# A change to a kernel

A Trainium2 kernel in raw Bass. Each change is traced through the code before it is run; then its result is given, and at the end why.

## The inputs

From the reference program:

~~~python
D_MODEL = 1024
BATCH = 1
SEQ = 512
DEPTH = 2
PLE_DIM = 256
N_EVEN = (DEPTH + 1) // 2
N_ODD = DEPTH // 2
DA_HEADS = 4
DA_HEAD_DIM = 64
DA_V_DIM = 2 * DA_HEAD_DIM
DA_QK_WIDTH = DA_HEADS * 2 * DA_HEAD_DIM
DA_WIDTH = DA_HEADS * DA_V_DIM
HG_HEADS = 4
HG_KDIM = 128
HG_VDIM = 128
HG_KWIDTH = HG_HEADS * HG_KDIM
HG_WIDTH = HG_HEADS * HG_VDIM
HG_CHUNK = 64
DL_HEADS = 16
DL_HEAD_DIM = D_MODEL // DL_HEADS
DL_PAIRS = ((128, 1), (512, 4), (2048, 16))
FFN_DIM = 4 * D_MODEL
ROPE_THETA = 500000.0
ROT_DIM = 64 // 4
ALPHA = (2 * DEPTH) ** 0.25
BETA = (8 * DEPTH) ** -0.25
LN_EPS = 1e-5
Q_BLOCK = 128
DEPTH_2 = 1
GRID_W = 64
N_MEM = 256
EPS = 1e-6
ATT_HEADS = 8
ATT_KV_HEADS = 2
ATT_HEAD_DIM = 64
ATT_WIDTH = ATT_HEADS * ATT_HEAD_DIM
KV_WIDTH = ATT_KV_HEADS * ATT_HEAD_DIM
ROPE_THETA_2 = 10000.0
SGU_GROUPS = 4
SGU_WIDTH = 512
SGU_GROUP_CH = SGU_WIDTH // SGU_GROUPS
SGU_CHUNK = 128
IN_COLS = ATT_WIDTH + 2 * KV_WIDTH + 2 * SGU_WIDTH + 2 * D_MODEL
TOP_K = 2
def setup_inputs(seed=0):
    out = dict(first_inputs(seed))
    for name, value in second_inputs(seed + 1).items():
        if name != "x":
            out[name + "_2"] = value
    return out
def setup_inputs(seed=0):
    import zlib
    import numpy as np
    out = dict(_drawn_inputs(seed))
    spreads = {}
    factors = {'da_lambda': 7.727,
     'da_subln_g': 7.756,
     'hg_lb_logits': 8.0,
     'hg_norm_g': 7.515,
     'ple_norm_g': 3.038,
     'g_q_2': 8.0,
     'g_k_2': 5.934,
     'sgu_ln_b_2': 5.336,
     'g_cross_2': 3.749,
     'g_mem_2': 2.675,
     'b_rg_2': 35.388,
     'b_re_2': 39.403}
    for name, (base, spread) in spreads.items():
        noise = np.random.default_rng([zlib.crc32(name.encode()), seed]).standard_normal(out[name].shape)
        drawn = base * np.exp(spread * noise) if base else spread * noise
        out[name] = __import__('jax').numpy.asarray(drawn.astype(out[name].dtype))
    for name, factor in factors.items():
        out[name] = (out[name] * factor).astype(out[name].dtype)
    return out
~~~

## The kernel

This version passes the check below. Parts that the changes do not touch are left out, as marked.

~~~python
import itertools
import numpy as np
import concourse.bass as bass
from concourse import mybir
from contextlib import ExitStack
F32 = mybir.dt.float32
F32R = mybir.dt.float32r
U32 = mybir.dt.uint32
ACT = mybir.ActivationFunctionType
ALU = mybir.AluOpType
AX = mybir.AxisListType
P = 128
S = 512
NT = S // P
D = 1024
DEPTH = 2
FFN = 4 * D
# ... lines 18 to 20 left out
N_MEM = 256
N_EXPERTS = 16
D_EXPERT = 512
HALF = 512
# ... lines 25 to 31 left out
C_CAUSAL = C_IDENT + P
# ... lines 33 to 84 left out
        self.after = None
        self.release = "bank_free"
        self.set0 = None
        self.banked = False
        self.chunks = [chunk0 + kc * j for j in range(len(srcs))]
class Plan:
    def __init__(self):
        self.groups, self.n_pieces, self.n_banks, self.done, self.freed = [], 0, 0, [], []
        self.before = []
    def place(self, body, trips=1):
        dn, db = sum(len(g.srcs) for g in body), sum(g.banks for g in body)
        first = True
        for _ in range(trips):
# ... lines 98 to 109 left out
            first = False
# ... lines 111 to 122 left out
class Steps:
    def __init__(self, eng, sem):
        self.eng, self.sem, self.n, self.i, self.stride = eng, sem, 0, None, 0
    def mark(self, ins):
        self.n += 1
        ins.then_inc(self.sem, 1)
        return self.n
    def wait(self, n=None):
        self.eng.wait_ge(self.sem, at(self.n if n is None else n, self.stride, self.i))
# ... lines 132 to 139 left out
def bass_two_blocks(nc, t, consts, route_consts, tokens, slot_y, out):
    ctx = ExitStack()
    with ctx:
# ... lines 143 to 145 left out
        def sem(name):
            if name not in sems:
                sems[name] = ctx.enter_context(nc.semaphore(name.replace(".", "_")))
            return sems[name]
# ... lines 150 to 157 left out
        XT, HT = (xt_h, xt_l), (ht_h, ht_l)
# ... lines 159 to 189 left out
        banks = ctx.enter_context(nc.psum_tensor("bank", [P, 8, HALF], F32))
        bank = [banks[:, b, :] for b in range(8)]
# ... lines 192 to 206 left out
        hg_g = small[:, o_hgg:o_hgg + P]
# ... lines 208 to 227 left out
        plan = Plan()
# ... lines 229 to 234 left out
        m0_hf, m0_hq, m0_hi, m0_hg = plan.place([
            Group("hf", pieces(w_in0, 2048), "feat", XT), Group("hq", pieces(w_in0, 1536), "feat", XT),
            tok("hi", w_in0, 2560), tok("hg", w_in0, 3072)])
        m0_q, m0_k, m0_v = plan.place([tok("q0", w_in0, 0), tok("k0", w_in0, 512), tok("v0", w_in0, 1024)])
# ... lines 239 to 242 left out
        HID = 8
        NQ = FFN // (HID * P)
# ... lines 245 to 256 left out
        def tail_groups(layer, w_out, hid0):
            outp = plan.place([tok("out0", w_out, 0), tok("out1", w_out, HALF)])
            wp = t["ple_w_proj"][layer]
            proj = plan.place([tok("proj0", wp, 0, lhs=HT), tok("proj1", wp, HALF, lhs=HT)])
            for g in proj:
                g.release, g.set0, g.banked = "freed_by_act", outp[1].set0, True
            ffn = ffn_groups(layer, hid0)
            wg = t["ple_w_gate"][layer]
            gate = plan.place([tok("gate0", wg, 0), tok("gate1", wg, HALF)])
            return outp, ffn, proj, gate
# ... lines 267 to 271 left out
        tail1 = tail_groups(1, t["od_w_out"][0], NQ * HID)
        tail1[0][0].set0, tail1[0][1].set0 = 0, 4
        for g in tail1[2]:
            g.set0 = tail1[0][1].set0
        m2_q, m2_kv = plan.place([tok("q2", w_in2, 0),
                                  Group("kv2", pieces(w_in2, 512, 256, 4), "tok", XT, kc=4, width=256)])
        m2_sv, m2_su = plan.place([tok("sv", w_in2, 1280), tok("su", w_in2, 768)])
# ... lines 279 to 282 left out
        for g in (m2_sv, m2_su, *m2_gates):
            g.release = "freed_by_act"
        for g in (m2_sv, m2_su, m2_gates[0]):
            g.set0, g.banked = m2_q.set0, True
        SIDE = m2_kv.set0
        ckv = t["w_ckv_2"][0]
        c_k, c_v, c_q = plan.place([Group("ck", pieces(ckv, 0), "feat", HT, toks=N_MEM),
                                    tok("cv", ckv, HALF, lhs=HT, banks=2),
                                    Group("cq", pieces(t["w_cq_2"][0], 0), "feat", XT)])
        c_q.release = c_k.release = "freed_by_act"
        c_k.set0 = c_q.set0 = m2_out[1].set0
# ... lines 294 to 299 stand in the diff
            g = Group(kind, [lambda e, j=j: w[e, j] for j in range(4)], "slot", None, banks=len(banks))
            g.bank = banks
            return g
        def tile_groups():
            return [slot_group("gate", wg, (0,)), slot_group("up", wu, (1,)), slot_group("down", wd, (3, 4))]
# ... lines 305 to 312 left out
        def used(n, i, dn, trips=2):
            name, base = plan.done[n]
            if i is None:
# ... lines 316 to 320 left out
        def freed(g, i):
            if i is None:
                return plan.freed[plan.before[g.g]]
            name, nxt = plan.freed[g.g - 2 + g.dg]
            name2, after = plan.freed[g.g - 2 + 2 * g.dg]
# ... lines 326 to 345 left out
        HI, HG = area(6144, NT, HALF), area(8192, NT, HALF)
# ... lines 347 to 352 left out
        q_stage, k_stage, d_v = (spare[:, 2048 * k:2048 * (k + 1)].rearrange("p (t d) -> p t d", t=NT) for k in range(3))
# ... lines 354 to 362 left out
        XN = area(0, NT, D)
# ... lines 364 to 371 left out
        c_ot, c_probs, c_pt, MEM = area(0, 2, NT, P), area(1024, 3, 2, S), area(8192, 2, 2, S), area(10240, 2, D)
# ... lines 373 to 391 left out
        un = Count()
        for name, k in (("diff", 16), ("dilated", 32), ("gqa", 16), ("cross", 8)):
            un.add(name, k)
        ot = Count()
# ... lines 396 to 410 left out
        diff_steps = [Step(pair(d_qt, d_kt, h, i, (i + 1) * P, h), (i + 1) * P, strip(C_CAUSAL, i),
# ... lines 412 to 420 left out
        cross_steps = [Step([(c_qt[:, h, toks_of(i + c)], c_kt[:, h, :]) for c in range(2)], N_MEM, None,
# ... lines 422 to 471 left out
        def _(sp):
# ... lines 473 to 488 left out
            def tail(groups):
                outp, ffn, proj, gate = groups
# ... lines 491 to 523 left out
            sp.wait_ge(sem("bank_full"), c_v.b + c_v.banks)
# ... lines 525 to 544 left out
        def _(pool):
# ... lines 546 to 561 left out
            def tail(layer, mixer):
                pool.wait_ge(sem("at_out"), un.start[mixer])
# ... lines 564 to 577 left out
            pool.wait_ge(sem("src_ready"), src.start["m2"] + NT)
# ... lines 579 to 581 left out
            pool.wait_ge(sem("ot_lo"), ot.start["cross"])
            load(MEM, t["mem_2"][0].rearrange("(t p) d -> p t d", p=P), "mem_in")
            pool.wait_ge(sem("ot_lo"), ot.start["cross"] + 4)
# ... lines 585 to 607 left out
        def _(act):
# ... lines 609 to 633 left out
            def attention(name, steps, probs, pt, ot_dst=None, extra=None):
                s0, n = un.start[name], len(steps)
                per = n // ot_chunks.get(name, 1)
                def exps(k):
                    w = steps[k]
                    if k >= 4:
                        act.wait_ge(sem("at_out"), s0 + k - 3)
                    if w.mask is None and k >= 3:
                        act.wait_ge(sem("at_trans"), s0 + k - 2)
                    for c in range(2):
                        p = probs[:, k % 3, c, 0:w.keys]
                        act.wait_ge(sem("at_max"), 2 * (s0 + k) + c + 1)
                        nc.scalar.activation(p, p if w.mask is not None else bank[2 * (k % 2) + c][:, 0:w.keys], ACT.Exp,
                                             scale=1.0 if w.mask is None else -1.0, bias=neg_max[:, k % 4, c:c + 1],
                                             accum_out=row_sum[:, k % 4, c:c + 1]).then_inc(sem("at_prob"), 1)
                def copy_pt(k):
                    w = steps[k]
                    act.wait_ge(sem("at_trans"), s0 + k + 1)
                    if k >= 2:
                        act.wait_ge(sem("at_values"), s0 + k - 1)
                    nc.scalar.copy(pt[:, k % 2, :, 0:w.keys], banks[:, T_BANK:T_BANK + 2, 0:w.keys])\
                        .then_inc(sem("at_ptcopy"), 1)
                def out_chunk(hp):
                    act.wait_ge(sem("ot_done"), hp + 1)
                    nc.scalar.copy(ot_dst[0][:, hp, :], bank[O_BANK][:, :]).then_inc(sem("ot_hi"), 1)
                for k in range(n + OT_LAG + 1):
                    if TRANS <= k < n + TRANS:
                        copy_pt(k - TRANS)
                    if k < n:
                        exps(k)
                    if ot_dst is not None and k >= OT_LAG and (k - OT_LAG) % per == per - 1:
                        out_chunk((k - OT_LAG) // per)
                    if extra:
                        extra(k)
            def pairs(name, steps, probs, pt, work):
                s0, n, h0, o0 = un.start[name], len(steps), pair_start[name], ot.start[name]
                def exps(k):
# ... lines 671 to 675 left out
                    for c in range(2):
                        p = probs[:, k % 3, c, 0:w.keys]
                        act.wait_ge(sem("at_max"), 2 * (s0 + k) + c + 1)
                        nc.scalar.activation(p, p if w.mask is not None else bank[2 * (k % 2) + c][:, 0:w.keys], ACT.Exp,
                                             scale=1.0 if w.mask is None else -1.0, bias=neg_max[:, k % 4, c:c + 1],
                                             accum_out=sums[:, k % 8, c:c + 1]).then_inc(sem("at_prob"), 1)
                for k in range(n + OT_LAG):
# ... lines 683 to 691 left out
                    if k >= 7 and k % 4 == 3:
                        hp = (k - 7) // 4
                        act.wait_ge(sem("at_out"), s0 + 4 * hp + 4)
# ... lines 695 to 712 left out
            def square_sums(name, src_v, tiles, waits, junk=JUNK, c=0):
# ... lines 714 to 719 left out
            def tail(layer, groups):
                outp, ffn, proj, gate = groups
# ... lines 722 to 731 left out
                    act.wait_ge(sem("bank_full"), g.b + i + 1)
                    nc.scalar.copy(E_[:, i, k * HALF:(k + 1) * HALF], bank[g.set0 + i][:, :])\
                        .then_inc(sem("freed_by_act"), 1)
# ... lines 735 to 759 left out
                square_sums(f"e{layer}", E_, NT, lambda i: [(sem("freed_by_act"), plan.freed[proj[1].g][1] - 3 + i)], c=8)
# ... lines 761 to 766 left out
                        act.wait_ge(sem("bank_full"), at(g.b + m + 1, g.db, i))
# ... lines 768 to 784 left out
                    act.wait_ge(sem("bank_full"), g.b + i + 1)
# ... lines 786 to 811 left out
                def last_sigmoid(i):
                    sigmoid(1, i)
                    if layer:
                        square_tile("m2", X[:, i, :], i, (sem("x2"), i + 1))
# ... lines 816 to 820 left out
                if layer:
                    square_tile("m2", X[:, 2, :], 2, (sem("x2"), 3))
# ... lines 823 to 841 left out
            for h in range(4):
                act.wait_ge(sem("bank_full"), m0_hf.b + h + 1)
                nc.scalar.activation(SGF[:, h, :], bank[m0_hf.set0 + h][:, :], ACT.Sigmoid).then_inc(sem("freed_by_act"), 1)
            split_for(m0_hq)
            for h in range(4):
                act.wait_ge(sem("bank_full"), m0_hq.b + h + 1)
                nc.scalar.activation(SGQ[:, h, :], bank[m0_hq.set0 + h][:, :], ACT.Sigmoid).then_inc(sem("hg.sq"), 1)
# ... lines 849 to 858 left out
            def take(g, dst):
                for i in range(NT):
                    act.wait_ge(sem("bank_full"), g.b + i + 1)
                    nc.scalar.copy(dst[:, i, :], bank[g.set0 + i][:, :]).then_inc(sem("freed_by_act"), 1)
# ... lines 863 to 865 left out
            for i in range(NT):
                act.wait_ge(sem("bank_full"), m0_hg.b + i + 1)
                nc.scalar.activation(SGG[:, i, :], bank[m0_hg.set0 + i][:, :], ACT.Sigmoid).then_inc(sem("hg.sg"), 1)
# ... lines 869 to 905 left out
                    act.wait_ge(sem("bank_full"), g.b + i + 1)
                    nc.scalar.activation(dst[:, i, :], bank[g.set0 + i][:, :], ACT.Gelu_apprx_tanh)\
                        .then_inc(sem("freed_by_act"), 1)
# ... lines 909 to 912 left out
                    act.wait_ge(sem("bank_full"), g.b + i + 1)
                    nc.scalar.activation(dst[:, i, :], bank[g.set0 + i][:, :], ACT.Sigmoid)\
                        .then_inc(sem("freed_by_act"), 1)
# ... lines 916 to 954 left out
            def cross_square(i):
                square_tile("cross", X[:, i, :], i, (sem("bank_free"), plan.freed[m2_out[1].g][1] - 3 + i))
# ... lines 957 to 960 left out
            hi_tile("cross", 0)
# ... lines 962 to 964 left out
            hi_tile("cross", 1)
# ... lines 966 to 968 left out
            hi_tile("cross", 2)
            split(n + 5, None, 0)
            hi_tile("cross", 3)
# ... lines 972 to 975 left out
                    act.wait_ge(sem("bank_full"), g.b + m + 1)
                    nc.scalar.activation(dst[:, m, :], bank[g.set0 + m][:, 0:n], ACT.Copy, scale=scale)\
                        .then_inc(sem("freed_by_act"), 1)
# ... lines 979 to 989 left out
            for i in range(NT):
                square_tile("moe", X[:, i, :], i, (sem("bank_free"), plan.freed[c_o[1].g][1] - 3 + i), moe_junk[:, :])
# ... lines 992 to 1011 left out
                act.wait_ge(sem("bank_full"), at(g.b + half + 1, g.db, i))
# ... lines 1013 to 1026 left out
                act.wait_ge(sem("bank_full"), at(gate.b + 1, gate.db, i))
# ... lines 1028 to 1059 left out
        def _(dve):
# ... lines 1061 to 1080 left out
                dve.wait_ge(sem("bank_full"), at(g.b + k + 1, g.db, i))
# ... lines 1082 to 1088 left out
            def evacuate(g, dst, cols=slice(0, HALF)):
                for i in range(g.banks):
                    V.tensor_copy(dst[:, i, cols], full(g, i)[:, 0:g.width]).then_inc(sem("bank_free"), 1)
# ... lines 1092 to 1122 left out
            def tile_stats(name, g_k, i):
                dve.wait_ge(sem("bank_free"), plan.freed[g_k][1] - 3 + i)
# ... lines 1125 to 1157 left out
            def rope_heads(g, stage, tmp0, last):
# ... lines 1159 to 1161 left out
                dve.wait_ge(sem("bank_free"), plan.freed[g.g][1])
# ... lines 1163 to 1180 left out
            def attention(name, steps, probs, finish, ot_dst=None, extra=None):
                s0, n = un.start[name], len(steps)
                per = n // ot_chunks.get(name, 1)
                def output(k):
                    dve.wait_ge(sem("at_values"), s0 + k + 1)
                    own.do(V.reciprocal(inv_sum[:, k % 2, :], row_sum[:, k % 4, :]))
                    if ot_dst is not None and k % per == 0 and k // per >= 2:
                        dve.wait_ge(sem("ot_done"), k // per - 1)
                    finish(k, steps[k], inv_sum[:, k % 2, :])
                for k in range(n + OT_LAG + 1):
                    if k < n:
                        row_max(s0, k, steps[k], probs)
                    if VALUES <= k < n + VALUES:
                        output(k - VALUES)
                    if ot_dst is not None and k >= OT_LAG and (k - OT_LAG) % per == per - 1:
                        hp = (k - OT_LAG) // per
                        dve.wait_ge(sem("ot_hi"), ot.start[name] + hp + 1)
                        V.tensor_tensor(ot_dst[1][:, hp, :], bank[O_BANK][:, :],
                                        ot_dst[0][:, hp, :].bitcast(F32), ALU.subtract).then_inc(sem("ot_lo"), 1)
                    if extra:
                        extra(k)
            def pairs(name, steps, probs, work):
                s0, n, h0, o0 = un.start[name], len(steps), pair_start[name], ot.start[name]
                for k in range(n + OT_LAG):
                    if k < n:
                        row_max(s0, k, steps[k], probs)
                    if k % 4 == 0 and k:
                        hp = k // 4 - 1
                        dve.wait_ge(sem("at_prob"), 2 * (s0 + k))
# ... lines 1210 to 1213 left out
                        V.tensor_copy(work[:, 0, :].rearrange("p (s c d) -> p s c d", s=4, c=2),
                                      inv.unsqueeze(3).to_broadcast([P, 4, 2, 64])).then_inc(sem("at_inv"), 1)
                    if k >= 7 and k % 4 == 3:
                        hp = (k - 7) // 4
                        dve.wait_ge(sem("ot_hi"), o0 + hp + 1)
                        V.tensor_tensor(xt_or(name)[1][:, hp, :], work[:, 2, :], xt_or(name)[0][:, hp, :].bitcast(F32),
                                        ALU.subtract).then_inc(sem("ot_lo"), 1)
                    if k >= 6 and k % 4 == 2:
# ... lines 1222 to 1225 left out
                        V.tensor_tensor(work[:, 2, :], bank[V_BANK][:, :], work[:, 1, :], ALU.mult)\
                            .then_inc(sem("at_out"), 4)
# ... lines 1228 to 1231 left out
            def scaled(k, w, inv):
                V.tensor_tensor(w.out.rearrange("p (c d) -> p c d", c=2),
                                bank[V_BANK][:, 0:2 * w.dv].rearrange("p (c d) -> p c d", c=2),
                                inv.unsqueeze(2).to_broadcast([P, 2, w.dv]), ALU.mult).then_inc(sem("at_out"), 1)
            def difference(k, w, inv):
                own.mark(V.tensor_tensor(inv[:, 1:2], inv[:, 1:2], nlam, ALU.mult))
                own.do(V.tensor_scalar(w.out, bank[V_BANK][:, 0:P], inv[:, 0:1], None, ALU.mult))
                V.scalar_tensor_tensor(w.out, bank[V_BANK][:, P:2 * P], inv[:, 1:2], w.out, ALU.mult, ALU.add)\
                    .then_inc(sem("at_out"), 1)
                dve.wait_ge(sem("at_out"), un.start["diff"] + k + 1)
                square_sum(w.out, 16 + 4 * (k % NT) + k // NT)
            def tail(layer, groups):
                outp, ffn, proj, gate = groups
                ln1, ln2 = f"ln1_{layer}", f"ln2_{layer}"
                def residual(k, i):
                    g, cols = outp[k], slice(k * HALF, (k + 1) * HALF)
                    V.scalar_tensor_tensor(Y[:, i, cols], X[:, i, cols], ALPHA, full(g, i)[:, :], ALU.mult, ALU.add)\
                        .then_inc(sem("bank_free"), 1)
# ... lines 1250 to 1260 left out
                dve.wait_ge(sem("bank_free"), plan.freed[outp[0].g][1])
# ... lines 1262 to 1295 left out
                def add_to_y(k, m, i):
                    y = Y[:, m, k * HALF:(k + 1) * HALF]
                    V.tensor_tensor(y, full(ffn[2 + k], m, i)[:, :], y, ALU.add).then_inc(sem("bank_free"), 1)
# ... lines 1299 to 1311 left out
                dve.wait_ge(sem("bank_free"), plan.freed[last - 1][1])
# ... lines 1313 to 1332 left out
                def gated_e(k, i):
# ... lines 1334 to 1336 left out
                    V.tensor_tensor(TMP[:, i, :], TMP[:, i, :], E_[:, i, cols], ALU.mult).then_inc(sem("bank_free"), 1)
                    dve.wait_ge(sem("bank_free"), plan.freed[g.g][1] - 3 + i)
# ... lines 1339 to 1362 left out
                    tile_rms("m2", X[:, i, :], XN[:, i, :], GAIN[0], i)
                dve.wait_ge(sem("gain_a"), gain_a["m2"])
# ... lines 1365 to 1368 left out
                lo_tile("m2", 0)
# ... lines 1370 to 1374 left out
                lo_tile("m2", 1)
                gated_e(1, 3)
                lo_tile("m2", 2)
                norm(3)
                lo_tile("m2", 3)
# ... lines 1380 to 1407 left out
                dve.wait_ge(sem("freed_by_act"), h + 1)
# ... lines 1409 to 1413 left out
            for h in range(4):
                dve.wait_ge(sem("hg.sq"), h + 1)
                V.tensor_tensor(HQ[:, h, :], full(m0_hq, h)[:, :], SGQ[:, h, :], ALU.mult).then_inc(sem("bank_free"), 1)
            dve.wait_ge(sem("bank_free"), plan.freed[m0_hq.g][1])
# ... lines 1418 to 1429 left out
            def decays(h):
                b = by_chunk(SGF[:, h, :])
                own.mark(V.tensor_tensor(by_chunk(DMID), b, b[:, :, 31:32].to_broadcast(chunks), ALU.subtract))
                V.tensor_tensor(by_chunk(DEND), b[:, :, 63:64].to_broadcast(chunks), b, ALU.subtract)\
                    .then_inc(sem("hg.d"), 1)
            def operands(h):
# ... lines 1436 to 1440 left out
                own.mark(V.tensor_tensor(by_pair(QA, 0), by_pair(HQ[:, h, :], 0), by_pair(EB, 0), ALU.mult))
                own.mark(V.tensor_tensor(by_pair(QB, 1), by_pair(HQ[:, h, :], 1), by_pair(EB, 1), ALU.mult))
            def masked(h):
                dve.wait_ge(sem("hg.a"), h + 1)
                pair = cst[:, C_PAIR:C_PAIR + P].bitcast(U32).unsqueeze(1).to_broadcast([P, NT, P])
                own.mark(V.copy_predicated(AM.rearrange("p (t s) -> p t s", s=P), pair,
# ... lines 1447 to 1463 left out
            def rope(g, stage):
                dve.wait_ge(sem("freed_by_act"), plan.freed[g.g][1])
                v = stage.rearrange("p t (g d) -> p t g d", d=64)
                x1, x2 = v[:, :, :, 0:8], v[:, :, :, 8:16]
                temps = [side[:, 256 * k:256 * (k + 1)].rearrange("p (t g d) -> p t g d", t=NT, d=8) for k in range(4)]
                rotate(x1, x2, cos1.unsqueeze(2), sin1.unsqueeze(2), [P, NT, 8, 8], temps, [x1], [x2], None)
                tell(sem("roped"))
            decays(0)
            split_for(m0_hi)
            operands(0)
            split(m0_hg.n + LOOK, None, 0)
            for h, g in enumerate((m0_hg, m0_q, m0_k, m0_v)):
# ... lines 1476 to 1495 stand in the diff
                        dve.wait_ge(sem("hg.sg"), i + 1)
                        V.tensor_tensor(HG[:, i, :], full(m0_hg, i)[:, :], SGG[:, i, :], ALU.mult).then_inc(sem("bank_free"), 1)
            head_out(3)
            own.wait()
            dve.sem_inc(sem("hg.read"), 1)
            dve.sem_inc(sem("hg.stat"), 1)
            def hgrn_norm(k):
# ... lines 1503 to 1505 left out
                if 2 <= k < 6:
                    i = k - 2
                    for h in range(4):
                        hv = slice(h * P, (h + 1) * P)
                        ins = V.scalar_tensor_tensor(HI[:, i, hv], HI[:, i, hv], rs[:, 4 * i + h:4 * i + h + 1],
                                                     HG[:, i, hv], ALU.mult, ALU.mult)
# ... lines 1512 to 1517 left out
            attention("diff", diff_steps, d_probs, difference, extra=hgrn_norm)
# ... lines 1519 to 1522 left out
            for i in range(NT):
                for h in range(4):
                    hv, col = slice(h * P, (h + 1) * P), 16 + 4 * i + h
                    ins = V.scalar_tensor_tensor(d_o[:, i, hv], d_o[:, i, hv], rs[:, col:col + 1], sub_g, ALU.mult, ALU.mult)
# ... lines 1527 to 1539 left out
            dve.wait_ge(sem("bank_free"), plan.freed[m2_q.g][1])
# ... lines 1541 to 1553 left out
            for i in range(NT):
                ps = full(m2_kv, i)
                own.mark(V.tensor_copy(kst[:, i, :], ps[:, 0:P]))
                V.tensor_copy(g_v[:, i, :], ps[:, P:2 * P]).then_inc(sem("bank_free"), 1)
# ... lines 1558 to 1569 left out
            dve.wait_ge(sem("freed_by_act"), plan.freed[m2_sv.g][1])
# ... lines 1571 to 1581 left out
            V.tensor_tensor(SV, SV, sgu_b.unsqueeze(1).to_broadcast(over_tiles), ALU.add).then_inc(sem("sgu.vn"), 1)
            split(m2_gates[0].n + 1, None, 0)
            split(m2_gates[0].n + 2, None, 0)
            for i in range(NT):
                dve.wait_ge(sem("sgu_mm"), i + 1)
                dve.wait_ge(sem("freed_by_act"), plan.freed[m2_su.g][1] - 3 + i)
                for g in range(4):
                    cols = slice(g * P, (g + 1) * P)
                    ins = V.scalar_tensor_tensor(SU[:, i, cols], bank[SIDE + i][:, cols], b_s[:, g:g + 1], SU[:, i, cols],
# ... lines 1591 to 1602 left out
            for k, g in enumerate(m2_att):
                split_for(g)
                dve.wait_ge(sem("freed_by_act"), plan.freed[m2_gates[3].g][1])
                for i in range(NT):
                    V.tensor_tensor(GA[k][:, i, :], full(g, i)[:, :], GA[k][:, i, :], ALU.mult)\
                        .then_inc(sem("bank_free"), 1)
            split_for(m2_sgu[0])
            for i in range(NT):
                V.tensor_tensor(GB[:, i, 0:HALF], full(m2_sgu[0], i)[:, :], GB[:, i, 0:HALF], ALU.mult)\
                    .then_inc(sem("bank_free"), 1)
            dve.wait_ge(sem("bank_free"), plan.freed[m2_sgu[0].g][1])
            for i in range(NT):
                V.tensor_tensor(GA[0][:, i, :], GA[0][:, i, :], GB[:, i, 0:HALF], ALU.add)
            def merge(i):
                V.tensor_tensor(GB[:, i, HALF:D], full(m2_sgu[1], i)[:, :], GB[:, i, HALF:D], ALU.mult)\
                    .then_inc(sem("bank_free"), 1)
                dve.wait_ge(sem("bank_free"), plan.freed[m2_sgu[1].g][1] - 3 + i)
# ... lines 1620 to 1636 left out
            def add_to_x(g, k, i):
                cols = slice(k * HALF, (k + 1) * HALF)
                V.tensor_tensor(X[:, i, cols], full(g, i)[:, :], X[:, i, cols], ALU.add).then_inc(sem("bank_free"), 1)
# ... lines 1640 to 1644 left out
                tile_rms("cross", X[:, i, :], XN[:, i, :], GAIN[1], i)
# ... lines 1646 to 1652 left out
            lo_tile("cross", 0)
# ... lines 1654 to 1658 left out
            lo_tile("cross", 1)
            cross_norm(3)
            split(n + 4, None, 0)
            lo_tile("cross", 2)
            split(n + 5, None, 0)
            lo_tile("cross", 3)
# ... lines 1665 to 1697 left out
            V.tensor_tensor(logits, bank[LOGITS][:, 0:80].rearrange("p (t g) -> p t g", g=20),
                            r_bias.unsqueeze(1).to_broadcast([P, NT, 20]), ALU.add).then_inc(sem("rt_read"), 1)
            dve.wait_ge(sem("rt_read"), 1)
            wide = [P, NT, 4]
            def best(v, m, shifted, key, one_hot, signal=None):
                own.do(V.tensor_reduce(m, v, AX.X, ALU.max))
                ins = V.tensor_tensor(shifted, v, m.unsqueeze(2).to_broadcast(wide), ALU.subtract)
# ... lines 1705 to 1774 left out
            for k in range(2):
                js = slice(NT * k, NT * k + NT)
# ... lines 1777 to 1806 left out
                dve.wait_ge(sem("bank_full"), at(up.b + 1, up.db, i))
# ... lines 1808 to 1816 left out
            with dve.Fori(0, PAIRS) as i:
# ... lines 1818 to 1835 left out
                                       ALU.mult, ALU.add).then_inc(sem("final_x"), 1)
                if i:
                    normalised(i - 1)
            normalised(NT - 1)
# ... lines 1840 to 1846 stand in the diff
                js, ms_ = js or range(len(g.srcs)), range(g.banks)
# ... lines 1848 to 1854 stand in the diff
                            name, free = freed(g, i)
                            pe.wait_ge(sem(name), free)
                    if m == 0:
                        pe.wait_ge(sem("w_lo"), at(n + 1, g.dn, i))
                    wh = w_h[:, n % SLOTS, :].rearrange("p (c n) -> p c n", c=g.kc)
                    wl = w_l[:, n % SLOTS, :].rearrange("p (c n) -> p c n", c=g.kc)
                    if g.after in seam:
# ... lines 1862 to 1865 left out
                        elif j == 0 or chunk // 4 != (chunk - g.kc) // 4:
                            pe.wait_ge(sem("tr_lo"), tr.start[g.after] + 2 * m + chunk // 4 + 1)
                    elif g.after == "x":
                        if m == 0 and j in (0, 2):
                            pe.wait_ge(sem("tr_lo"), tr.start["x"] + (7 if j == 0 else 8))
                    elif g.after and (j == 0 or m == 0):
# ... lines 1872 to 1874 left out
                    for kk in range(g.kc):
# ... lines 1876 to 1879 left out
                        for p, (a, b) in enumerate(((hi_op, wh), (hi_op, wl), (lo_op, wh))):
                            first, last = j == kk == p == 0, j == last_piece and kk == g.kc - 1 and p == 2
                            if g.form == "tok":
                                mm = T.matmul(bank[set0 + m][:, 0:g.width], a[:, c, toks_of(m)], b[:, kk, :],
                                              start=first, stop=last)
                            else:
                                mm = T.matmul(bank[set0 + m][:, 0:g.toks], b[:, kk, m * P:(m + 1) * P],
                                              a[:, c, 0:g.toks], start=first, stop=last)
                    if j == last_piece:
                        mm.then_inc(sem("bank_full"), 1)
                    elif m == g.banks - 1:
# ... lines 1891 to 1893 left out
            def transpose_tile(name, src_tile, i):
                v = seam[name]
                pe.wait_ge(sem("src_ready"), src.start[name] + i + 1)
                if i < 2:
                    k = max(k for k in range(v.k) if plan.groups[k].set0 == v.first[0])
                    pe.wait_ge(sem(plan.freed[k][0]), plan.freed[k][1])
                elif v.own_banks:
                    pe.wait_ge(sem(plan.freed[v.k][0]), plan.freed[v.k][1] - (2 if i == 2 else 0))
# ... lines 1902 to 1907 left out
            def seam_tile(name, v, i):
                return lambda: transpose_tile(name, tiles_of(v), i)
            def all_free(g):
                for k in (g - 1, g):
                    pe.wait_ge(sem(plan.freed[k][0]), plan.freed[k][1])
            def transpose(name, src_tile, tiles=NT, waits=()):
                chunks = tr_chunks.get(name, 8)
                for i in range(tiles):
                    for s_, v_ in waits[i]:
                        pe.wait_ge(s_, v_)
                    for c in range(chunks):
                        mm = T.transpose(tr_bank(name, c)[:, toks_of(i)], src_tile(i, c), ident)
                        if i == tiles - 1:
# ... lines 1921 to 1923 left out
            def src_waits(name, tiles=NT):
                return [[(sem("src_ready"), src.start[name] + i + 1)] for i in range(tiles)]
# ... lines 1926 to 1937 left out
            def scores(s0, k, w):
                for c, (q, key) in enumerate(w.scores):
                    if k >= 2:
                        pe.wait_ge(sem("at_prob" if w.mask is None else "at_max"), 2 * (s0 + k - 2) + c + 1)
                    T.matmul(bank[2 * (k % 2) + c][:, 0:w.keys], q, key, start=True, stop=True)\
                        .then_inc(sem("at_scores"), 1)
            def trans(s0, k, w, probs):
                if k >= 1:
                    pe.wait_ge(sem("at_ptcopy"), s0 + k)
                for c in range(2):
                    pe.wait_ge(sem("at_prob"), 2 * (s0 + k) + c + 1)
# ... lines 1949 to 1955 stand in the diff
                    w = steps[k]
                    pe.wait_ge(sem("at_ptcopy"), s0 + k + 1)
                    if k >= 1:
                        pe.wait_ge(sem("at_out"), s0 + k)
                    for c in range(2):
                        for b, v in enumerate(w.values[c]):
                            mm = T.matmul(bank[V_BANK][:, c * w.dv:(c + 1) * w.dv], pt[:, k % 2, c, toks_of(b)], v,
                                          start=b == 0, stop=b == len(w.values[c]) - 1)
                    mm.then_inc(sem("at_values"), 1)
                for k in range(n + OT_LAG + 1):
                    if k < n:
                        scores(s0, k, steps[k])
                    if TRANS <= k < n + TRANS:
                        trans(s0, k - TRANS, steps[k - TRANS], probs)
                    if VALUES <= k < n + VALUES:
                        values(k - VALUES)
                    if ot_src is not None and k >= OT_LAG and (k - OT_LAG) % per == per - 1:
                        hp = (k - OT_LAG) // per
                        pe.wait_ge(sem("at_out"), s0 + per * (hp + 1))
                        if hp >= 1:
                            pe.wait_ge(sem("ot_lo"), ot.start[name] + hp)
                        for i in range(NT):
                            mm = T.transpose(bank[O_BANK][:, toks_of(i)], ot_src[:, hp % 2, i, :], ident)
# ... lines 1979 to 1985 stand in the diff
                s0, n, h0 = un.start[name], len(steps), pair_start[name]
                for k in range(n + VALUES):
                    if k < n:
                        scores(s0, k, steps[k])
                    if TRANS <= k < n + TRANS:
                        t_ = k - TRANS
                        trans(s0, t_, steps[t_], probs)
                    if k >= VALUES:
                        v_, w = k - VALUES, steps[k - VALUES]
                        pe.wait_ge(sem("at_ptcopy"), s0 + v_ + 1)
                        if v_ % 4 == 0 and v_:
                            pe.wait_ge(sem("at_out"), s0 + v_)
                        for b in range(w.keys // P):
                            for c in range(2):
                                mm = T.matmul(bank[V_BANK][rows_of(c), toks_of(v_ % 4)], w.values[c][b],
                                              pt[:, v_ % 2, c, toks_of(b)], start=b == 0, stop=b == w.keys // P - 1)
                        mm.then_inc(sem("at_values"), 1)
                    if k % 4 == 1 and k >= 5:
                        hp = (k - 5) // 4
                        pe.wait_ge(sem("at_inv"), h0 + hp + 1)
                        if hp:
                            pe.wait_ge(sem("at_out"), s0 + 4 * hp)
                        for i in range(4):
                            mm = T.transpose(bank[B_BANK][:, toks_of(i)], work[:, 0, toks_of(i)], ident)
                        mm.then_inc(sem("at_spread"), 1)
                    if k == n:
# ... lines 2012 to 2025 stand in the diff
                    product(outp[0], js=(1, 2))
                transpose(f"p{layer}", tiles_of(PTOK), waits=[[(sem("p_in"), 16 * (layer + 1))]] * NT)
                if layer:
                    pe.wait_ge(sem("ot_lo"), ot.start["dilated"] + ot_chunks["dilated"])
                product(outp[0], js=(3,))
                pe.wait_ge(sem("tr_lo"), tr.start[f"p{layer}"] + 2)
                ln1, ln2 = f"ln1_{layer}", f"ln2_{layer}"
                nxt, v = ("m2", XN) if layer else ("x1", X)
# ... lines 2034 to 2041 stand in the diff
                    product(g, NQ - 1)
                product(ffn[3], NQ - 1, tiles=True, then={(2, 1): seam_tile(ln2, X, 0), (3, 1): seam_tile(ln2, X, 1)})
                product(gate[0], tiles=True, then={(0, 2): seam_tile(ln2, X, 2), (1, 3): seam_tile(ln2, X, 3)})
                product(gate[1], tiles=True, then={(2, 1): seam_tile(nxt, v, 0), (3, 1): seam_tile(nxt, v, 1)})
# ... lines 2046 to 2056 left out
            for g in (m0_hf, m0_hq, m0_hi):
                product(g)
            def hgrn_scores(h):
                if h == 0:
                    pe.wait_ge(sem("bank_free"), plan.freed[m0_hq.g][1])
# ... lines 2062 to 2069 left out
            def hgrn_states(h):
                pe.wait_ge(sem("freed_by_act"), plan.freed[m0_hi.g][1])
# ... lines 2072 to 2087 left out
            for h, g in enumerate((m0_hg, m0_q, m0_k, m0_v)):
                product(g, then={(1, 1): lambda h=h: hgrn_scores(h), (1, 2): lambda h=h: hgrn_states(h),
                                 (1, 3): lambda h=h: hgrn_out(h)})
            all_free(m0_v.g)
            query_chunks("q0", tiles_of(q_stage), 4)
            pe.wait_ge(sem("hg.read"), 1)
            query_chunks("k0", tiles_of(k_stage), 4)
# ... lines 2095 to 2105 left out
            attention("diff", diff_steps, d_probs, d_pt, extra=hgrn_transposed)
            tail(0, tail0)
            seq = (*m1_qk, *m1_v)
            product(seq[0], tiles=True, then={(0, 1): seam_tile("x1", X, 2), (1, 1): seam_tile("x1", X, 3)})
            for k, g in enumerate(seq):
                if 1 <= k <= 4:
                    product(g, then={(2, 2): lambda k=k: query_chunks(f"qk{k - 1}", tiles_of(l_stage), 4)})
                    copied(f"qk{k - 1}", 4)
                elif k:
                    product(g)
# ... lines 2116 to 2122 stand in the diff
                query_chunks("q2", tiles_of(g_stage), 4)
            def keys_transposed():
                copied("q2", 4)
                query_chunks("kv2", lambda i, c: k_dup[:, i, 2 * c:2 * c + 2, :], 2)
# ... lines 2127 to 2135 left out
                    for g in range(4):
                        mm = T.matmul(bank[SIDE + i][:, toks_of(g)], ws_t[:, g, :], SV[:, i, toks_of(g)],
                                      start=True, stop=True)
                    mm.then_inc(sem("sgu_mm"), 1)
# ... lines 2140 to 2146 stand in the diff
            pe.wait_ge(sem("tr_lo"), tr.start["sgu"] + 4)
            pairs("gqa", gqa_steps, g_probs, g_pt, g_work, 0, m2_gates[1])
            product(m2_gates[1], js=(1, 2, 3))
            pe.wait_ge(sem("ot_lo"), ot.start["gqa"] + ot_chunks["gqa"])
            def merged_tile(i):
                return lambda: transpose_tile("merged", lambda i, c: GA[c // 4][:, i, toks_of(c % 4)], i)
            for g in (*m2_gates[2:], *m2_att, m2_sgu[0]):
                product(g)
            product(m2_sgu[1], tiles=True, then={(m + 1, 1): merged_tile(m) for m in range(3)})
# ... lines 2156 to 2164 left out
            product(m2_out[0], tiles=True, then={(0, 1): merged_tile(3), (2, 3): memory_transposed})
            pe.wait_ge(sem("tr_lo"), tr.start["mem"] + 4)
            product(m2_out[1], tiles=True, then={(2, 1): seam_tile("cross", XN, 0), (3, 1): seam_tile("cross", XN, 1)})
            product(c_k, then={(3, 0): seam_tile("cross", XN, 2), (3, 2): seam_tile("cross", XN, 3)})
            pe.wait_ge(sem("tr_lo"), tr.start["cross"] + 6)
# ... lines 2170 to 2177 stand in the diff
                pe.wait_ge(sem("tr_lo"), tr.start["moe"] + i + 1)
                for c in range(8):
                    mm = T.matmul(bank[LOGITS][:, 20 * i:20 * i + 20], RT[:, c, toks_of(i)], rt_raw[:, c, :],
                                  start=c == 0, stop=c == 7)
# ... lines 2182 to 2189 left out
            all_free(c_o[1].g)
# ... lines 2191 to 2230 left out
                    mm.then_inc(sem("bank_full" if j == 3 else "piece_used"), 1)
# ... lines 2232 to 2263 left out
                            mm.then_inc(sem("bank_full"), 1)
# ... lines 2265 to 2306 left out
~~~

## The check

Each version is built for the chip and then run in the instruction-level simulator with its race detector on. The run must end, and the outputs must be finite and agree with the reference within bounds. A version can fail by a data race, a semaphore race, a deadlock, NaN or inf, wrong values, a read of memory that it has not written, or a refusal by the build. The simulator fills memory that was never written with NaN and refuses most reads of bytes that still belong to an earlier tile.

## Change 1, to the kernel above

~~~diff
--- before.py
+++ after.py
@@ -294,6 +294,7 @@
         c_v.set0 = 4 - c_k.set0
         c_k.banked = True
         c_o = plan.place([tok(f"co{c}", t["w_co_2"][0], c * HALF) for c in range(2)])
+        c_o[0].set0, c_o[1].set0 = 0, 4
         wg, wu = (t[name][0].rearrange("e (j p c) n -> e j p (c n)", p=P, c=2) for name in ("w_gate_2", "w_up_2"))
         wd = t["w_down_2"][0].rearrange("e (j p) n -> e j p n", p=P)
         def slot_group(kind, w, banks):
@@ -1476,20 +1477,19 @@
                 if h:
                     split(g.n + LOOK, None, 0)
                     head_out(h - 1)
-                    decays(h)
-                    if h == 1:
-                        heads_g = HG.rearrange("p t (h d) -> p (t h) d", d=P)
-                        dve.wait_ge(sem("bank_free"), plan.freed[m0_hg.g][1])
-                        own.mark(V.tensor_tensor(heads_g, heads_g, hg_g.unsqueeze(1).to_broadcast([P, 16, P]), ALU.mult))
-                    elif h == 2:
-                        rope(m0_q, q_stage)
-                    else:
-                        rope(m0_k, k_stage)
                     operands(h)
                 split(g.n + LOOK + 1, None, 0)
+                if h == 1:
+                    heads_g = HG.rearrange("p t (h d) -> p (t h) d", d=P)
+                    dve.wait_ge(sem("bank_free"), plan.freed[m0_hg.g][1])
+                    own.mark(V.tensor_tensor(heads_g, heads_g, hg_g.unsqueeze(1).to_broadcast([P, 16, P]), ALU.mult))
+                elif h:
+                    rope(*((m0_q, q_stage) if h == 2 else (m0_k, k_stage)))
                 masked(h)
                 split(g.n + LOOK + 2, None, 0)
                 states(h)
+                if h < 3:
+                    decays(h + 1)
                 split(g.n + LOOK + 3, None, 0)
                 if h == 0:
                     for i in range(NT):
@@ -1840,7 +1840,7 @@
         @block.tensor
         def _(pe):
             T = nc.tensor
-            def product(g, i=None, js=None, tiles=False, then=None):
+            def product(g, i=None, js=None, tiles=False, then=None, first=None):
                 set0 = g.set0
                 hi_op, lo_op = g.lhs
                 last_piece = len(g.srcs) - 1
@@ -1848,7 +1848,9 @@
                 for m, j in [(m, j) for m in ms_ for j in js] if tiles else [(m, j) for j in js for m in ms_]:
                     n = g.n + j
                     if j == 0 and plan.before[g.g] is not None:
-                        if (tiles or g.banked) and i is None:
+                        if first:
+                            pe.wait_ge(sem(first[0]), first[1] - 3 + m)
+                        elif (tiles or g.banked) and i is None:
                             name, free = freed(g, i)
                             pe.wait_ge(sem(name), free - (plan.groups[plan.before[g.g]].banks - 1 - m))
                         elif m == 0:
@@ -1949,7 +1951,7 @@
                     for b in range(w.keys // P):
                         mm = T.transpose(bank[T_BANK + c][:, toks_of(b)], probs[:, k % 3, c, toks_of(b)], ident)
                 mm.then_inc(sem("at_trans"), 1)
-            def attention(name, steps, probs, pt, ot_src=None, extra=None):
+            def attention(name, steps, probs, pt, ot_src=None, extra=None, follower=None):
                 s0, n = un.start[name], len(steps)
                 per = n // ot_chunks.get(name, 1)
                 def values(k):
@@ -1979,7 +1981,10 @@
                         mm.then_inc(sem("ot_done"), 1)
                     if extra:
                         extra(k)
-                pe.wait_ge(sem("at_out"), s0 + n)
+                    if follower and k == n:
+                        pe.wait_ge(sem("at_prob"), 2 * (s0 + n))
+                        pe.wait_ge(sem("ot_lo"), ot.start[name] + 2)
+                        product(follower, js=(0,))
                 if ot_src is not None:
                     pe.wait_ge(sem("ot_lo"), ot.start[name] + ot_chunks[name])
             def pairs(name, steps, probs, pt, work, chunks, follower):
@@ -2012,14 +2017,15 @@
                         pe.wait_ge(sem("at_prob" if steps[0].mask is None else "at_max"), 2 * (s0 + n))
                         pe.wait_ge(sem("ot_lo"), ot.start[name] + chunks)
                         product(follower, js=(0,))
-                pe.wait_ge(sem("at_out"), s0 + n)
             def tail(layer, groups):
                 outp, ffn, proj, gate = groups
                 if layer == 0:
                     def heads_transposed():
                         transpose("mix0a", tiles_of(d_o), waits=src_waits("mix0a"))
                     pe.wait_ge(sem("tr_lo"), tr.start["mix0b"] + 4)
-                    product(outp[0], js=(0, 1), then={(1, 1): heads_transposed})
+                    product(outp[0], js=(0, 1), then={
+                        (1, 0): lambda: pe.wait_ge(sem("at_out"), un.start["diff"] + len(diff_steps)),
+                        (1, 1): heads_transposed})
                     pe.wait_ge(sem("tr_lo"), tr.start["mix0a"] + 4)
                     product(outp[0], js=(2,))
                 else:
@@ -2034,8 +2040,10 @@
                 product(outp[1], tiles=True, then={(2, 1): seam_tile(ln1, X, 0), (3, 1): seam_tile(ln1, X, 1)})
                 product(proj[0], then={(0, 0): seam_tile(ln1, X, 2)})
                 product(proj[1], then={(0, 0): seam_tile(ln1, X, 3)})
-                all_free(proj[1].g)
-                with pe.Fori(0, NQ - 1) as i:
+                product(ffn[0], 0, first=plan.freed[proj[1].g])
+                for g in ffn[1:]:
+                    product(g, 0)
+                with pe.Fori(1, NQ - 1) as i:
                     for g in ffn:
                         product(g, i)
                 for g in ffn[:3]:
@@ -2116,7 +2124,7 @@
             all_free(seq[-1].g)
             pairs("dilated", dilated_steps, l_probs, l_pt, l_work, 6, tail1[0][0])
             tail(1, tail1)
-            product(m2_q, tiles=True, then={(0, 1): seam_tile("m2", XN, 2), (1, 2): seam_tile("m2", XN, 3)})
+            product(m2_q, tiles=True, then={(0, 1): seam_tile("m2", XN, 2), (1, 3): seam_tile("m2", XN, 3)})
             product(m2_kv)
             def queries_transposed():
                 pe.wait_ge(sem("bank_free"), plan.freed[m2_kv.g][1])
@@ -2140,7 +2148,7 @@
             def sgu_transposed():
                 pe.wait_ge(sem("src_ready"), src.start["sgu"] + NT)
                 transpose("sgu", tiles_of(SU), waits=[[]] * NT)
-            product(m2_sv, then={(2, 2): queries_transposed})
+            product(m2_sv, then={(0, 3): queries_transposed})
             product(m2_su, then={(1, 1): keys_transposed, (0, 3): sgu_product})
             product(m2_gates[0], then={(3, 1): sgu_transposed})
             all_free(m2_gates[0].g)
@@ -2170,8 +2178,8 @@
             product(c_v)
             product(c_q)
             all_free(c_q.g)
-            attention("cross", cross_steps, c_probs, c_pt, c_ot)
-            product(c_o[0])
+            attention("cross", cross_steps, c_probs, c_pt, c_ot, follower=c_o[0])
+            product(c_o[0], js=(1,))
             product(c_o[1], tiles=True, then={(2, 1): seam_tile("moe", xn, 0), (3, 1): seam_tile("moe", xn, 1)})
             def route(i):
                 pe.wait_ge(sem("tr_hi"), tr.start["moe"] + i + 1)
~~~

### Trace

**Step 1, the hunks in order.**
(a) `c_o[0].set0, c_o[1].set0 = 0, 4` fixes the PSUM sets of the cross output groups.
(b) VectorE HGRN loop: `decays(h)` becomes `decays(h + 1)` after `states(h)`. The gain multiply and the ropes move after `operands(h)`. This touches DMID, DEND, `hg.d`, HG and the stages.
(c) `product` gains `first`.
(d) TensorE `attention` gains `follower` and loses its last `at_out` wait.
(e) `pairs` loses its last `at_out` wait.
(f) tail 0 waits for `at_out` at `(1, 0)`.
(g) FFN trip 0 is peeled and `all_free(proj[1].g)` is removed.
(h) `m2_q` moves seam tile 3 to `(1, 3)`.
(i) `m2_sv` moves the query transposes to `(0, 3)`.
(j) Cross passes `c_o[0]` as follower, then runs `js=(1,)`.

**Step 2, meaning of the `then` keys and the constants.** `product(m2_sgu[1], tiles=True, then={(m + 1, 1): merged_tile(m)...})` fits only keys of the form (m, j). VectorE `pairs` runs `range(n + OT_LAG)` and must reach k = n+3 for its last chunk without meeting k = n+4, where k % 4 == 0. Hence OT_LAG = 4. PE scores use banks 0 to 3. T_BANK takes two of the others, and V_BANK and O_BANK the rest.

**Step 3, (b) counts.** `decays(0)` stands before the loop, and `if h < 3` gives 1, 2, 3: four `hg.d` increments as before. Head 1 is prepared at the end of h=0, and `operands(1)` follows `head_out(0)`. Does this overwrite DMID or DEND while ScalarE reads head 0? `operands(h)` and `states(h)` use the exponentials of head h and both precede `decays(h + 1)`, but their bodies and the ScalarE side are left out. In the other direction, ScalarE's refill of EB is gated by `hg.d`, whose instruction now follows `operands(h)` and `states(h)` on the FIFO VectorE queue. `head_out(h)` is no longer ahead of it, and its body is left out. No printed line has it reading EB, DMID or DEND.

**Step 4, (b) ropes.** At h=2, `rope(m0_q, q_stage)` waits for `plan.freed[m0_q.g]`, a ScalarE evacuation of the preceding group. It now stands after one more split, so it holds back less than before. At h=3 the same holds for m0_k. At h=1, HG was written at the end of h=0 with `bank_free` increments, and the moved block keeps `dve.wait_ge(sem("bank_free"), plan.freed[m0_hg.g][1])`. HG is first multiplied into HI in `hgrn_norm`, later. The rope temporaries in `side` now come after `operands(h)`; the overlap of `side` with QA or QB is in lines left out. Nothing printed shows one.

**Step 5, (d) and (j), progress.** Cross has 8 steps in 4 chunks, so per = 2. Chunk 1 is transposed at k = 4+3 = 7, before the follower at k = 8. The wait `ot_lo >= start + 2` is met by ScalarE `out_chunk(1)` and VectorE's subtraction, both at their k = 7. `at_prob >= 2*(s0+8)` needs `exps(7)`, which waits for `at_out >= s0+4`. Values 3 are issued at k = 3+VALUES; `pairs` needs its k = 17 inside `range(n + VALUES)`, so VALUES is at least 2, and it sits below OT_LAG. That is before k = 8. Could the weight piece be missing, since VectorE must finish its own attention loop? Splits run ahead by LOOK (`split(g.n + LOOK, ...)`), and the existing followers in `pairs` use the same lead. The exact cross splits are left out.

**Step 6, (d) data.** The contraction of 512 in two pieces gives kc = 2, so piece 0 reads chunks 0 and 1, which `ot_lo + 2` covers. `product(c_o[0], js=(1,))` runs after `ot_lo + 4`. Piece 0 writes banks 0 to 3. Their readers, `row_max` and the unmasked `exps`, are complete once `at_prob` reaches 2*(s0+8), because `exps` waits for `at_max`. Later trips write only the T, V and O banks. This explains hunk (a): set 0 is needed here. `c_o[1]` in 4 to 7 comes after `ot_lo + 4`: chunk 3's transposes wait for `at_out >= s0+8`, closing V_BANK, the subtraction closes O_BANK, and `values(7)` waits for `at_ptcopy >= s0+8`, closing the T banks.

**Step 7, (f).** Diff has no `ot_src`, so nothing after its loop waits for `at_out`. Counting groups (seven before tail 0), alternating sets would put `outp[0]` in 4 to 7. Piece 0 then writes banks 4 and 5 before the wait, and 6 and 7 after it. T banks 4 and 5 are free since the last `values` waits for `at_ptcopy`. Should the set be 0, the last `trans` has waited for `at_prob` and the scores are consumed. The head transposes at `(1, 1)` come after the wait. T_BANK = 4 is an inference from this layout.

**Step 8, (e).** For gqa, `product(m2_gates[1], js=(1, 2, 3))` continues in the follower's banks, then `ot_lo` in full is waited for, which implies every `at_out`. For dilated, `outp[0]` has set 0, but `transpose("p1")` precedes the full `ot_lo` wait. Might it write V_BANK while VectorE multiplies out of it? It needs two banks for 256 columns. `tr_bank` is left out. Its first two banks of the free set would be 4 and 5, the T banks, already released by `at_ptcopy`. This remains the least visible point.

**Step 9, (c) and (g).** `product(ffn[0], 0, first=...)` at j=0 waits for `freed_by_act` at last-3+m. For m = 0..3 the waits reach the full count, so both proj groups are read before `ffn[1]` starts. If `ffn[0]` shares proj's set, the waits match tile by tile. If it takes the other set, that set was released by `outp[0]` already, as the ln1 transposes required, and the `tr_lo` waits in `product` are unchanged. Integer i already works in `product(g, NQ - 1)`. `ffn[1]` at i=0 computes the same count as the old first trip. Trips are 0, then 1 to NQ-2, then the final one: the totals match the other engines.

**Step 10, (h) and (i).** Seam tile 3 at `(1, 3)` still precedes m = 3, its first user, and follows tile 2 at `(0, 1)`. The query transposes at `(0, 3)` still precede `keys_transposed` in `m2_su`, and write the kv set after its `bank_free` wait, while `m2_sv` writes `m2_q`'s set. They now need piece 3 of `m2_sv`, which the LOOK lead should have split. Those VectorE lines are left out.

**Step 11, forecast.** No printed line yields a fault. The riskiest new access is the follower's write of banks 0 to 3 inside cross attention, closed by `pe.wait_ge(sem("at_prob"), 2 * (s0 + n))` together with `ot_lo + 2`. The residual risk is a race, from `p1` transposes against V_BANK or from HGRN scratch reuse. The version is expected to pass.

Verdict before the run: it passes the check (chance of passing: 75 in 100).

### Result

The version failed with a data race.

~~~text
PsumBankConflict: PSUM bank conflict (core 0): PE WRITE(bank) and the earlier Activation READ(bank) both use PSUM bank 5, partitions 0-31, and nothing orders them: the earlier instruction is Activation instruction #569 and engine PE is only synchronized with Activation instructions through #568.
Prior Instruction I-2661 : ACT TensorCopy wait:S[bank_full]>=154 out=[dt.float32@arena_set+5632:[[17408, 128], [1, 512]]] in=[dt.float32@bank_set+2560:[[4096, 128], [1, 512]]]  update:S[freed_by_act]++1
Current Instruction I-11979 :  PE Matmult out=[dt.float32@bank_set+2560:[[4096, 128], [1, 512]]] in=[dt.float32r@xt_h_set:[[4096, 128], [1, 512]], dt.float32r@w_h_set+128:[[4096, 128], [1, 128]]] start_tensor_calc=True stop_tensor_calc=False tile_size=(128, 128) tile_position=(0, 0) 
~~~

## Trying a fix

ScalarE's copy waits for `bank_full` 154 and reads bank 5. Counting four banks per group gives 28 before tail 0, 88 in it and 24 before tail 1; `proj[1].b` is then 116 + 24 + 8 + 4 = 152, so this is tile 1 of `proj[1]` in layer 1, copied into `E_`. The PE write has `start` set, 512 tokens of `xt_h` and weights at +128: feature form, m = 1, set 4, likely `ffn[0]` of the peeled trip. TensorE is ordered only after copy #568. The change removed `all_free(proj[1].g)` and replaced trip 0's own wait by `first`; the message shows that this hand-over does not order bank 5. A repair must close all of `proj` before any FFN write in either set. `all_free` before the peeled trip does that with both groups' own counts.

~~~diff
--- before.py
+++ after.py
@@ -2041,6 +2041,6 @@
                 product(proj[0], then={(0, 0): seam_tile(ln1, X, 2)})
                 product(proj[1], then={(0, 0): seam_tile(ln1, X, 3)})
-                product(ffn[0], 0, first=plan.freed[proj[1].g])
-                for g in ffn[1:]:
+                all_free(proj[1].g)
+                for g in ffn:
                     product(g, 0)
                 with pe.Fori(1, NQ - 1) as i:
~~~

`all_free` waits for the last copies of both `proj` groups, so copy #569 is ordered before every FFN write, and `ffn[0]` again takes the wait of the old first trip. Waits only are added, and ScalarE's copies need no FFN result, so a deadlock is unlikely. The peeled trip stays. Open risks are the later hunks that the run has not reached, among them the transposes of `m2_sv` and the cross follower. Chance of passing: 66 in 100.

The patched version passed the check.

The run confirms that closing `proj` before the peeled trip removes the conflict; the version was not run on a chip. The patch adds more order than needed: "must close all of `proj`" is false, since one wait per tile suffices, and that overlap is given up. "Waits only are added" is false: `first`'s wait goes. The unused `first` in `product` remains to be mended. The message itself gives bank 5. That the write belongs to `ffn[0]`, and the counts of 88 and 24, rest partly on left-out lines. No hunk was tested alone.

## Why change 1 failed

`product` already uses the name `first` as a local. Its matmul loop runs `first, last = j == kk == p == 0, ...`, so the new parameter survives only until the first matmul. For `ffn[0]` at m = 0 it is still the tuple, and PE waits for `first[1] - 3`, one copy of `proj[1]`. That tile's matmuls end with p = 2, leaving `first` False. At m = 1 to 3 `if first:` fails, the next test fails because i is 0, and `elif m == 0` fails. No wait for the bank's release is issued.

Before the change, `all_free(proj[1].g)` had ordered all four copies ahead of the loop, and the patch relies on it again.

The chip is exposed too. By the Trainium skill's PSUM page, a TensorE write and a ScalarE read meeting in one bank and quadrant raise `PSUM_COLLISION` and spoil the read. Whether they overlap in time was not run.

The trace in hindsight. Step 9 went wrong: "For m = 0..3 the waits reach the full count". It evaluated `first[1] - 3 + m` for every m and assumed that `first` keeps its argument through the loop. Running m = 0 and then m = 1 by hand through the printed body, which also passes the name as `start=first`, shows the missing waits. The conclusion that "both proj groups are read before `ffn[1]` starts" loses its ground: only one copy of `proj[1]` is awaited through this parameter. The sentence "If `ffn[0]` shares proj's set, the waits match tile by tile" is false for the same reason: only tile 0 has its wait. Step 11's "No printed line yields a fault" is false too, since the line that rebinds `first` is printed.

Step 11 ranked the `p1` transposes and HGRN scratch as the residual risks. The message names neither, and the patched version leaves both as they were and passed. Step 1 recorded hunk (c) only as "`product` gains `first`", without comparing the name with the function's locals.

To carry over. When a change adds a parameter to a function that emits instructions in a loop, search the whole body for assignments to that name, and evaluate the guard on the second iteration as well as the first. A rebound name can silently drop a wait.
